# A change to a kernel

A Trainium2 kernel in Tile for eight cores. Each change is traced through the code before it is run; then its result is given, and at the end why.

## The inputs

From the reference program:

~~~python
D_MODEL = 1024
BATCH = 1
SEQ = 1024
DEPTH = 2
GRID_W = 64
CTX_LEN = 256
EPS = 1e-6
N_MOD = 6
A_HEADS = 8
A_KV_HEADS = 2
A_GROUP = A_HEADS // A_KV_HEADS
A_HEAD_DIM = 64
A_WIDTH = A_HEADS * A_HEAD_DIM
A_KV_WIDTH = A_KV_HEADS * A_HEAD_DIM
A_SCALE = A_HEAD_DIM ** -0.5
ROPE_THETA = 10000.0
ROPE_FREQS = A_HEAD_DIM // 4
Q_BLOCK = 128
B_GROUPS = 4
B_WIDTH = D_MODEL // 2
B_GROUP_DIM = B_WIDTH // B_GROUPS
POOL_WINDOWS = (2, 4, 8, 16)
EVEN_IN = A_WIDTH + 2 * A_KV_WIDTH + B_WIDTH
EVEN_OUT = A_WIDTH + B_WIDTH
C_HEADS = 16
C_HEAD_DIM = D_MODEL // C_HEADS
C_WIDTH = C_HEADS * C_HEAD_DIM
C_SCALE = C_HEAD_DIM ** -0.5
NA_ROWS_MAX = 8
NA_COLS = 16
N_GROUPS = 4
E_PER_GROUP = 8
N_EXPERTS = N_GROUPS * E_PER_GROUP
TOP_K = 2
D_EXPERT = D_MODEL // 2
MOE_BLOCK = 128
kernel_name = 'hybrid_gqa_pool_natten_hmoe_diffusion'
_drawn_inputs = setup_float32
def setup_float32(seed: int = 0) -> dict:
    key = jax.random.key(0)
    ks = iter(jax.random.split(key, 32))
    n_even = (DEPTH + 1) // 2
    n_odd = DEPTH // 2
    D = D_MODEL
    def nrm(shape, scale):
        return jax.random.normal(next(ks), shape, jnp.float32) * scale
    return {
        'x': nrm((BATCH, SEQ, D), 1.0),
        'c': nrm((BATCH, D), 1.0),
        'ctx': nrm((BATCH, CTX_LEN, D), 1.0),
        'c_ctx': nrm((D,), 1.0),
        'ada_w': nrm((DEPTH, D, N_MOD * D), 0.5 * D ** -0.5),
        'ada_b': nrm((DEPTH, N_MOD * D), 0.02),
        'norm_mix_g': 1.0 + nrm((DEPTH, D), 0.1),
        'norm_ffn_g': 1.0 + nrm((DEPTH, D), 0.1),
        'even_w_in': nrm((n_even, D, EVEN_IN), D ** -0.5),
        'even_w_out': nrm((n_even, EVEN_OUT, D), EVEN_OUT ** -0.5),
        'a_q_gain': 1.0 + nrm((n_even, A_HEAD_DIM), 0.1),
        'a_k_gain': 1.0 + nrm((n_even, A_HEAD_DIM), 0.1),
        'pool_w': nrm((n_even, B_GROUPS, B_GROUP_DIM, B_GROUP_DIM), B_GROUP_DIM ** -0.5),
        'pool_scale': 1.0 + nrm((n_even, B_WIDTH), 0.1),
        'odd_w_in': nrm((n_odd, D, 3 * C_WIDTH), D ** -0.5),
        'odd_w_out': nrm((n_odd, C_WIDTH, D), C_WIDTH ** -0.5),
        'na_rel_bias': nrm((n_odd, C_HEADS, 2 * NA_ROWS_MAX - 1, 2 * NA_COLS - 1), 0.5),
        'moe_w_group': nrm((DEPTH, D, N_GROUPS), D ** -0.5),
        'moe_b_group': nrm((DEPTH, N_GROUPS), 0.01),
        'moe_w_expert': nrm((DEPTH, D, N_EXPERTS), D ** -0.5),
        'moe_b_expert': nrm((DEPTH, N_EXPERTS), 0.01),
        'moe_w1': nrm((DEPTH, N_EXPERTS, D, D_EXPERT), D ** -0.5),
        'moe_w3': nrm((DEPTH, N_EXPERTS, D, D_EXPERT), D ** -0.5),
        'moe_w2': nrm((DEPTH, N_EXPERTS, D_EXPERT, D), D_EXPERT ** -0.5),
        'final_g': 1.0 + nrm((D,), 0.1),
    }
def setup_float32(seed=0):
    import zlib
    import numpy as np
    out = dict(_drawn_inputs(seed))
    spreads = {}
    factors = {'a_q_gain': 8.0,
     'a_k_gain': 8.0,
     'na_rel_bias': 4.161,
     'moe_b_group': 19.508,
     'moe_b_expert': 7.968}
    for name, (base, spread) in spreads.items():
        noise = np.random.default_rng([zlib.crc32(name.encode()), seed]).standard_normal(out[name].shape)
        drawn = base * np.exp(spread * noise) if base else spread * noise
        out[name] = jnp.asarray(drawn.astype(out[name].dtype))
    for name, factor in factors.items():
        out[name] = (out[name] * factor).astype(out[name].dtype)
    return out
def setup_inputs():
    return {k: jnp.asarray(v).astype(jnp.bfloat16) for k, v in setup_float32(0).items()}
~~~

## The kernel

This version passes the check below. Parts that the changes do not touch are left out, as marked.

~~~python
import contextlib
import numpy as np
import ml_dtypes
import concourse.bass as bass
from concourse import mybir
AF = mybir.ActivationFunctionType
OP = mybir.AluOpType
AX = mybir.AxisListType
F32, BF, F16 = mybir.dt.float32, mybir.dt.bfloat16, mybir.dt.float16
G8 = [list(range(8))]
NEG = -30000.0
BIG = 1.0e30
CAP = 32
EPS = 1e-6
def input_shard_spec():
    al = ("core_a", "core_b", "hbm")
    return {"ada_w": (None, None, al), "ada_b": (None, al)}
def _tables():
    blob = np.zeros((128, 800 + 6 * 128), np.float32)
    p = np.arange(128)
    blob[:, 0:128] = np.eye(128)
    blob[:, 128:256] = (p[:, None] // 64 == p[None, :] // 64)
# ... lines 23 to 62 left out
def kernel(tc, ins, outs):
    nc = tc.nc
    V, A, PE, PL, SY = nc.vector, nc.scalar, nc.tensor, nc.gpsimd, nc.sync
# ... lines 66 to 68 left out
    tab_d = nc.inline_tensor(tab_np, name="tabt")
    def allgather(dst, src, pat="R p f -> S p R f"):
        with tc.collective(replica_groups=G8, shared_outs=[dst], sems=1) as cc:
            inc = cc.remote_dma_broadcast_einops(dst, src, remote_sem=cc.sems[0], repeat=pat)
            cc.wait_inc(cc.sems[0], inc, acquire=[dst])
    def alltoall(dst, src, pat):
        with tc.collective(replica_groups=G8, shared_outs=[dst], sems=1) as cc:
            inc = cc.remote_dma_broadcast_einops(dst, src, remote_sem=cc.sems[0], rearrange=pat)
            cc.wait_inc(cc.sems[0], inc, acquire=[dst])
    def bulk(out, in_, gate=None):
        d = SY.dma_start(out=out, in_=in_)
        if gate is not None:
            after(d, gate)
        return d
    ET = mybir.EngineType
    def after(i, gate, sync=True):
        c = mybir.DependencyClass.Sync if sync else mybir.DependencyClass.NoSync
        tc.add_manual_dep(i.ins, gate.ins.name, mybir.DependencyInfo(c, mybir.DependencyReason.DATA), reason="order of the loads")
        return i
    cnt = [0]
    def evac(out, in_):
        cnt[0] += 1
        if cnt[0] % 2:
            V.tensor_copy(out, in_)
        else:
            A.copy(out, in_)
    with tc.tile_pool(name="per", bufs=1) as per, tc.tile_pool(name="wts", bufs=1) as wts, contextlib.ExitStack() as top0:
        top = top0.enter_context(contextlib.ExitStack())
        stack = top.enter_context(contextlib.ExitStack())
        A.preload_act_table_set("natural_log_exp_and_others")
        r8 = lambda a: a.flatten().rearrange("(k p) -> k p", p=128)
        vecc = per.tile([16, 128], BF, name="vecc")
        SY.dma_start(out=vecc[0:8, :], in_=r8(ins["c"][:]))
        SY.dma_start(out=vecc[8:16, :], in_=r8(ins["c_ctx"][:]))
        blob = per.tile([128, 1568], BF, name="blob")
        A.dma_start(out=blob[:], in_=blob_d[:])
        mx = top.enter_context(tc.tile_pool(name="mx0", bufs=1))
        mB = stack.enter_context(tc.tile_pool(name="mB", bufs=1))
        xa = mB.tile([128, 1024], BF, name="xa")
        A.dma_start(out=xa[:], in_=ins["x"][0, bass.ds(pid * 128, 128), :])
        xb = mB.tile([64, 1024], BF, name="xb")
        A.dma_start(out=xb[0:32, :], in_=ins["ctx"][0, bass.ds(pid * 32, 32), :])
        pl_ = (pid + 7) % 8
        pr_ = (pid + 1) % 8
        A.dma_start(out=xb[32:40, :], in_=ins["ctx"][0, bass.ds(pl_ * 32 + 24, 8), :])
        A.dma_start(out=xb[40:48, :], in_=ins["ctx"][0, bass.ds(pr_ * 32, 8), :])
        A.dma_start(out=xb[48:56, :], in_=ins["x"][0, bass.ds(pl_ * 128 + 120, 8), :])
        A.dma_start(out=xb[56:64, :], in_=ins["x"][0, bass.ds(pr_ * 128, 8), :])
        adab = per.tile([1, 2 * 768], BF, name="adab")
        SY.dma_start(out=adab[:], in_=ins["ada_b"][:].flatten().rearrange("(o n) -> o n", o=1))
        ebuf = lambda e: wts.tile([128, 12288], BF, name=f"ex{e}")
# ... lines 120 to 122 left out
        win = ebuf(3)[:, 0:10240].rearrange("p (k n) -> p k n", k=8)
        def load_win(a, b, gate=None):
            bulk(win[:, :, a:b], ins["even_w_in"][0, :, a:b].rearrange("(k p) n -> p k n", p=128), gate)
        load_win(512, 768)
        tab = mx.tile([128, 928], F32, name="tab")
        vec = per.tile([64, 128], BF, name="vec")
        PL.memset(vec[:], 0.0)
        PL.dma_start(out=vec[16:32, :], in_=r8(ins["norm_mix_g"][:]))
        PL.dma_start(out=vec[32:48, :], in_=r8(ins["norm_ffn_g"][:]))
        PL.dma_start(out=vec[48:56, :], in_=r8(ins["final_g"][:]))
        PL.dma_start(out=vec[56:60, :], in_=r8(ins["pool_scale"][:]))
        for i, nm in ((60, "a_q_gain"), (61, "a_k_gain")):
            PL.dma_start(out=vec[i:i + 1, :].rearrange("o (a d) -> o a d", a=2), in_=ins[nm][:].unsqueeze(1).to_broadcast([1, 2, 64]))
        PL.dma_start(out=tab[:], in_=tab_d[bass.ds(pid, 1)].rearrange("o p a -> p (o a)"))
        rope = tab[:, 0:256].rearrange("p (a t) -> p a t", a=2)
        pt = tab[:, 256:928]
        ident, bones, ones, permm = (blob[:, i * 128:(i + 1) * 128] for i in range(4))
# ... lines 140 to 142 left out
        id16 = per.tile([128, 128], F16, name="id16")
        V.tensor_copy(id16[:], ident)
        iota = per.tile([128, 32], F16, name="iota")
        V.tensor_scalar(iota[:], blob[:, 640:672], 1000.0, None, OP.add)
        vecT = per.tile([128, 64], F32, name="vecT")
        gsw = per.tile([128, 2], F32, name="gsw")
        sT = per.tile([128, 16], F16, name="sT")
        xres = per.tile([128, 8, 160], F32, name="xres")
        mods = [per.tile([128, 6, 8, 2], F32, name=f"mods{l}") for l in range(2)]
        wr = [per.tile([128, 8, 36], BF, name=f"wr{l}") for l in range(2)]
        wrb = [per.tile([1, 36], BF, name=f"wrb{l}") for l in range(2)]
        AA = [[per.tile([128, 8, 2], F32, name=f"A{l}{i}") for i in range(2)] for l in range(2)]
        def load_router(gate):
            pdma = lambda **kw: after(PL.dma_start(**kw), gate)
            pw_ = mx.tile([128, 4, 128], BF, name="pw")
            pdma(out=pw_[:], in_=ins["pool_w"][0].rearrange("g c d -> c g d"))
            for l in range(2):
                pdma(out=wr[l][:, :, 0:4], in_=ins["moe_w_group"][l].rearrange("(k p) n -> p k n", p=128))
                pdma(out=wr[l][:, :, 4:36], in_=ins["moe_w_expert"][l].rearrange("(k p) n -> p k n", p=128))
                pdma(out=wrb[l][:, 0:4], in_=ins["moe_b_group"][l:l + 1, :])
                pdma(out=wrb[l][:, 4:36], in_=ins["moe_b_expert"][l:l + 1, :])
            return pw_
        wout = [None, None]
        def load_wout(l, gate=None):
            w = wts.tile([128, 8, 1024], BF, name="wout")
            src = ins[("even_w_out", "odd_w_out")[l]][0]
            for h in range(2):
                bulk(w[:, h * 4:h * 4 + 4, :], src[h * 512:h * 512 + 512].rearrange("(c p) n -> p c n", p=128), gate)
            wout[l] = w
        def load_expert(l, e, gate=None):
            res = []
            t = ebuf(e)
            for i, (nm, k) in enumerate((("w1", 8), ("w3", 8), ("w2", 4))):
                w = t[:, i * 4096:i * 4096 + 4096].rearrange("p (k n) -> p k n", k=k)
                bulk(w, ins["moe_" + nm][l, bass.ds(pid + e * 8, 1)].rearrange("o (k p) f -> p (o k) f", p=128), gate)
                res.append(w)
            return res
        wodd = wts.tile([128, 8, 3, 128], BF, name="wodd")
        def ada_layer(l, aw, psp, sbp, mid=None):
            ps = psp.tile([128, 6, 2], F32, name="mm")
# ... lines 183 to 187 left out
            ml = sbp.tile([128, 12], F32, name="modl")
# ... lines 189 to 198 left out
        def rstd_of(src, T, psp, sbp, fast16):
            sq = sbp.tile([128, 8, T], BF, name="sq")
# ... lines 201 to 205 left out
            ss = psp.tile([128, T], F32, name="mm")
            for k in range(8):
                PE.matmul(ss[:], ones, sq[:, k, :], start=(k == 0), stop=(k == 7))
            r = sbp.tile([128, T], F32, name="rstd")
# ... lines 210 to 213 left out
        def norm_pre(src, T, psp, sbp, fast16=False):
            r = rstd_of(src, T, psp, sbp, fast16)
            t = sbp.tile([128, 8, T], F16, name="nmt")
            for (a, b, E) in ((0, 3, V), (6, 8, PL), (3, 6, V)):
                E.tensor_mul(t[:, a:b], src[:, a:b], r[:].unsqueeze(1).to_broadcast([128, b - a, T]))
            return t
        def norm_post(t, T, segs, Am, Bm, hp):
            h = hp.tile([128, 8, T], F16, name="nmh")
            for k in range(8):
                for (a, b, w) in segs:
                    if k % 4 != 3:
                        V.tensor_scalar(h[:, k, a:b], t[:, k, a:b], Am[:, k, w:w + 1], Bm[:, k, w:w + 1], OP.mult, OP.add)
                    else:
                        A.activation(h[:, k, a:b], t[:, k, a:b], AF.Identity, scale=Am[:, k, w:w + 1], bias=Bm[:, k, w:w + 1])
            return h
        def norm_mod(src, T, segs, Am, Bm, psp, sbp, hp=None):
            return norm_post(norm_pre(src, T, psp, sbp), T, segs, Am, Bm, hp or sbp)
        BT, BI = [], []
        def bias_tables(gate):
            rb = per.tile([30, 128], BF, name="rb")
            scr = nc.dram_tensor("scr_bias", [30, 64, 128], BF)
# ... lines 235 to 237 left out
            BT[:] = [per.tile([128, 16, 64], BF, name=f"BT{h}") for h in range(2)]
            BI[:] = [per.tile([128, 9, 64], BF, name=f"BI{h}") for h in range(2)]
# ... lines 240 to 250 left out
        if True:
            xT = mx.tile([128, 8, 192], BF, name="xT")
            Cq, Sq, Ck, Sk = (mx.tile([128, 128], F32, name=n) for n in ("Cq", "Sq", "Ck", "Sk"))
            man = tc.manual_schedule(engines={ET.PE, ET.DVE, ET.Activation})
            man.__enter__()
            with tc.tile_pool(name="psA", bufs=2, space=bass.MemoryType.PSUM) as psp:
                tv0 = psp.tile([128, 16], BF, name="tr")
                PE.transpose(tv0[:], vecc[:], ident[0:16, 0:16])
                cT = mx.tile([128, 16], F32, name="cT")
                V.tensor_copy(cT[:], tv0[:])
                sc1 = mx.tile([128, 16], F32, name="sc1")
# ... lines 262 to 265 left out
                for k2 in range(2):
                    ta = psp.tile([128, 4, 128], BF, name="tr")
                    tb = psp.tile([128, 4, 64], BF, name="tr2")
# ... lines 269 to 277 left out
                def gains():
                    tv = psp.tile([128, 64], BF, name="tr")
                    PE.transpose(tv[:], vec[:], ident[0:64, 0:64])
                    V.tensor_copy(vecT[:], tv[:])
                    gb = mx.tile([128, 2], BF, name="gb")
                    V.tensor_copy(gb[:], vecT[:, 60:62])
                    gp = psp.tile([128, 2], F32, name="mm")
# ... lines 285 to 294 left out
            qf = mx.tile([128, 4, 2, 128], F16, name="qf")
            qc = mx.tile([128, 4, 32], F16, name="qc")
            PL.memset(qf[:], 0.0)
            pay = mx.tile([128, 480], F16, name="pay")
            U = mx.tile([128, 4, 192], F32, name="U")
            KV = mx.tile([128, 8, 480], F16, name="KV")
            with tc.tile_pool(name="psB", bufs=1, space=bass.MemoryType.PSUM) as psp, tc.tile_pool(name="mT", bufs=1) as mT:
                own = slice(16, 176)
                vp = psp.tile([128, 256], F32, name="vp")
                kp = psp.tile([128, 160], F32, name="kp")
                for k in range(8):
                    PE.matmul(kp[:], win[:, k, 512:640], h0[:, k, own], start=(k == 0), stop=(k == 7))
                kraw = mT.tile([128, 160], F16, name="kraw")
                A.copy(kraw[:], kp[:])
                sqk = mT.tile([128, 160], BF, name="sqk")
                A.activation(sqk[:], kp[:], AF.Square)
                ssk = psp.tile([128, 2, 160], F32, name="ssk")
                kd = psp.tile([128, 2, 160], F32, name="kd")
                kpp = psp.tile([128, 2, 128], F32, name="kpp")
# ... lines 314 to 321 left out
                rk = mT.tile([128, 2, 160], F32, name="rk")
# ... lines 323 to 325 left out
                k1 = mT.tile([128, 2, 160], F32, name="k1")
                k2_ = mT.tile([128, 2, 128], F32, name="k2")
# ... lines 328 to 337 left out
                qp = psp.tile([128, 4, 256], F32, name="qp")
# ... lines 339 to 341 left out
                qraw = mT.tile([128, 4, 160], F16, name="qraw")
                A.copy(qraw[:], qp[:, :, 0:160])
                sqq = mT.tile([128, 4, 160], BF, name="sqq")
                A.activation(sqq[:], qp[:, :, 0:160], AF.Square)
                qpp = psp.tile([128, 4, 128], F32, name="kpp")
                PE.matmul(qpp[:], permm, qraw[:, :, 0:128], start=True, stop=True)
                rq = mT.tile([128, 4, 160], F32, name="rq")
                ssq = psp.tile([128, 2, 160], F32, name="kd")
                ssq2 = psp.tile([128, 2, 160], F32, name="ssk")
# ... lines 351 to 355 left out
                q1 = mT.tile([128, 4, 160], F32, name="q1")
                q2 = mT.tile([128, 4, 128], F32, name="q2")
# ... lines 358 to 365 left out
                up = psp.tile([128, 4, 256], F32, name="qp")
# ... lines 367 to 378 left out
            mC = stack.enter_context(tc.tile_pool(name="mC", bufs=1))
            mxb = stack.enter_context(tc.tile_pool(name="mx0b", bufs=2))
            S2 = mC.tile([128, 4, 192], F32, name="S2")
            S4 = mC.tile([128, 3, 192], F32, name="S4")
            pooled = mx.tile([128, 4, 160], F16, name="pooled")
            ptm = mC.tile([128, 4, 160], F32, name="ptm")
# ... lines 385 to 395 left out
            aT = mx.tile([128, 8, 160], F16, name="aT")
            aN = mx.tile([128, 8, 64], F16, name="aN")
            VC = mx.tile([128, 2, 128], F16, name="VC")
            with tc.tile_pool(name="psC", bufs=2, space=bass.MemoryType.PSUM) as psp:
                for i in range(2):
                    t = psp.tile([128, 128], F16, name="pt")
                    vct = mxb.tile([128, 4, 32], F16, name="vct")
# ... lines 403 to 412 left out
                def softmax(S, n):
                    ng = mxb.tile([128, 1], F32, name="ng")
                    V.tensor_reduce(ng[:], S, AX.X, OP.max, negate=True)
                    P = mxb.tile([128, 1280], F16, name="P")
                    rs = mxb.tile([128, 1], F32, name="rs")
                    A.activation(P[:, 0:n], S, AF.Exp, bias=ng[:], accum_out=rs[:])
                    V.reciprocal(rs[:], rs[:])
                    return P, rs
                def transp(P, nch):
                    PT = mxb.tile([128, 10, 128], F16, name="PT")
                    for a in range(0, nch, 8):
                        b = min(nch, a + 8)
                        tp = psp.tile([128, 8, 128], F16, name="pt")
                        for i in range(a, b):
                            PE.transpose(tp[:, i - a, :], P[:, i * 128:i * 128 + 128], id16[:])
                        evac(PT[:, a:b, :], tp[:, 0:b - a, :])
                    return PT
                for g in range(2):
                    ko = g * 160
                    vch = [KV[:, r, 352 + g * 64:416 + g * 64] for r in range(8)] + [VC[:, i, g * 64:g * 64 + 64] for i in range(2)]
                    for hd in range(4 * g, 4 * g + 4):
                        c = hd // 2
                        S = psp.tile([128, 1280], F32, name="S")
# ... lines 436 to 440 left out
                        PT = transp(P, 10)
                        o = psp.tile([128, 64], F32, name="pt")
# ... lines 443 to 445 left out
                    S = psp.tile([128, 1280], F32, name="S")
# ... lines 447 to 451 left out
                    PT = transp(P, 2)
                    o = psp.tile([128, 64], F32, name="pt")
# ... lines 454 to 457 left out
                for c in range(4):
                    t = psp.tile([128, 128], F16, name="pt")
                    PE.transpose(t[:], aN[:, 2 * c:2 * c + 2].rearrange("p a b -> p (a b)"), id16[:])
                    evac(aT[:, c, 0:128], t[:])
                for g in range(4):
                    m_ = psp.tile([128, 160], F32, name="pt")
# ... lines 464 to 466 left out
            with tc.tile_pool(name="psE", bufs=1, space=bass.MemoryType.PSUM) as psq:
                ada_layer(1, aw1, psq, mx)
            with tc.tile_pool(name="psD", bufs=4, space=bass.MemoryType.PSUM) as psp:
                for dc in range(8):
                    y = psp.tile([128, 160], F32, name="y")
                    for k in range(8):
                        PE.matmul(y[:], wout[0][:, k, dc * 128:dc * 128 + 128], aT[:, k, :], start=(k == 0), stop=(k == 7))
                    for (a, b, w) in ((0, 128, 0), (128, 160, 1)):
                        V.scalar_tensor_tensor(xres[:, dc, a:b], y[:, a:b], mods[0][:, 2, dc, w:w + 1], xT[:, dc, 16 + a:16 + b], OP.mult, OP.add)
        stack.close()
        top.close()
        def moe(l, T, xw, segs):
            nt, tp = (2, 80) if T == 160 else (1, 128)
            with tc.tile_pool(name=f"mo{l}", bufs=1) as mo, contextlib.ExitStack() as stack:
                gt = mo.tile([1, 1], F16, name="gt")
                SWT = mo.tile([128, 8, T], F16, name="SWT")
                XR = [mo.tile([128, 8, 2, 8, CAP], F16, name=f"XR{h}") for h in range(2)]
                with tc.tile_pool(name=f"psF{l}", bufs=2, space=bass.MemoryType.PSUM) as psp, tc.tile_pool(name=f"md{l}", bufs=1) as md, tc.tile_pool(name=f"mob{l}", bufs=2) as mob:
                    hN = md.tile([128, nt, 1024], F16, name="hN")
                    Sel = md.tile([128, nt, 4, 8, CAP], F16, name="Sel")
                    SelW = md.tile([128, nt, 4, 2, 8, 16], F16, name="SelW")
                    h2 = norm_mod(xres[:, :, 0:T], T, segs, AA[l][1], mods[l][:, 3], psp, md)
                    lg = psp.tile([128, nt, 36], F32, name="mm")
                    for j in range(nt):
                        for k in range(8):
                            PE.matmul(lg[0:tp, j, :], h2[:, k, j * tp:(j + 1) * tp], wr[l][:, k, :], start=(k == 0), stop=False)
                        PE.matmul(lg[0:tp, j, :], ones[0:1, 0:tp], wrb[l][0:1, :], start=False, stop=True)
                    L = md.tile([128, nt, 36], F32, name="L")
                    V.tensor_copy(L[0:tp], lg[0:tp])
                    for j in range(nt):
                        tr = psp.tile([128, 8, 128], F16, name="tr")
# ... lines 498 to 500 left out
                    def t_(n, name, dt=F32):
                        return md.tile([128, nt, n], dt, name=name)[0:tp]
                    Lq = L[0:tp]
                    gl, el = Lq[:, :, 0:4], Lq[:, :, 4:36]
                    b_ = lambda a, n: a.to_broadcast([tp, nt, n])
                    gm = t_(1, "gm")
                    V.tensor_reduce(gm, gl, AX.X, OP.max)
                    gd = t_(4, "gd")
                    V.tensor_sub(gd, gl, b_(gm, 4))
                    ge = t_(4, "ge")
                    A.activation(ge, gd, AF.Exp)
                    pen = t_(4, "pen")
                    V.tensor_scalar(pen, gd, 0.0, -BIG, OP.is_lt, OP.mult)
                    em = t_(32, "em")
                    V.tensor_add(em.rearrange("p j (g e) -> p j g e", g=4), el.rearrange("p j (g e) -> p j g e", g=4),
                                 pen.unsqueeze(3).to_broadcast([tp, nt, 4, 8]))
                    m1, m2, gs = t_(1, "m1"), t_(1, "m2"), t_(1, "gs")
                    V.tensor_reduce(m1, em, AX.X, OP.max)
                    e1, e2 = t_(32, "e1"), t_(32, "e2")
                    V.tensor_tensor(e1, em, b_(m1, 32), OP.is_equal)
                    em2 = t_(32, "em2")
                    V.scalar_tensor_tensor(em2, e1, -BIG, em, OP.mult, OP.add)
                    V.tensor_reduce(m2, em2, AX.X, OP.max)
                    V.tensor_tensor(e2, em2, b_(m2, 32), OP.is_equal)
                    M = t_(32, "M", BF)
                    V.tensor_add(M, e1, e2)
                    ps = psp.tile([128, nt, 32], F32, name="mm")
                    PE.matmul(ps[0:tp, 0, :], triu[0:tp, 0:tp], M[:, 0, :], start=True, stop=True)
                    if nt == 2:
                        PE.matmul(ps[0:tp, 1, :], triu[0:tp, 0:tp], M[:, 1, :], start=True, stop=False)
                        PE.matmul(ps[0:tp, 1, :], ones[0:tp, 0:tp], M[:, 0, :], start=False, stop=True)
                    posm = t_(32, "posm", F16)
                    V.scalar_tensor_tensor(posm, M, 1000.0, ps[0:tp], OP.mult, OP.add)
                    for j in range(nt):
                        for hh in range(2):
                            sl = slice(hh * 2, hh * 2 + 2)
                            V.tensor_tensor(Sel[0:tp, j, sl].rearrange("p a b c -> p (a b) c"),
                                            posm[:, j, hh * 16:hh * 16 + 16].unsqueeze(2).to_broadcast([tp, 16, CAP]),
                                            iota[0:tp].unsqueeze(1).to_broadcast([tp, 16, CAP]), OP.is_equal)
                    for hh in range(2):
                        XS = mob.tile([128, 8, 2, 8, CAP], F16, name="XS")
                        for k in range(8):
                            px = psp.tile([128, 2, 8, CAP], F32, name="px")
                            for j in range(nt):
                                PE.matmul(px[:].rearrange("p a b c -> p (a b c)"), hN[0:tp, j, k * 128:k * 128 + 128],
                                          Sel[0:tp, j, 2 * hh:2 * hh + 2].rearrange("p a b c -> p (a b c)"), start=(j == 0), stop=(j == nt - 1))
                            for a in range(2):
                                evac(XS[:, :, a, k, :], px[:, a])
                        alltoall(XR[hh][:].rearrange("p r a k c -> p r (a k c)"), XS[:].rearrange("p r a k c -> p r (a k c)"), "R p S f -> S p R f")
                    V.tensor_reduce(gs, ge, AX.X, OP.add)
                    dd, ed, w1_, w2_ = t_(1, "dd"), t_(1, "ed"), t_(1, "w1_"), t_(1, "w2_")
                    V.tensor_sub(dd, m2, m1)
                    A.activation(ed, dd, AF.Exp)
                    V.tensor_scalar(dd, ed, 1.0, None, OP.add)
# ... lines 555 to 557 left out
                    W = t_(32, "W")
                    V.tensor_mul(e1, e1, b_(w1_, 32))
                    V.tensor_mul(e2, e2, b_(w2_, 32))
                    V.tensor_add(W, e1, e2)
                    W16 = t_(32, "W16", F16)
                    V.tensor_copy(W16, W)
                    for j in range(nt):
                        for e in range(4):
                            PL.tensor_mul(SelW[0:tp, j, e].rearrange("p b s c -> p s b c"), Sel[0:tp, j, e].rearrange("p s (b c) -> p s b c", b=2),
                                          W16[:, j, e * 8:e * 8 + 8].unsqueeze(2).unsqueeze(3).to_broadcast([tp, 8, 2, 16]))
                    for e in range(4):
                        for b in range(2):
                            tr = psp.tile([128, T], F16, name="tr")
                            for j in range(nt):
                                PE.transpose(tr[:, j * tp:(j + 1) * tp], SelW[0:tp, j, e, b].rearrange("p s c -> p (s c)"), id16[0:tp, 0:tp])
                            V.tensor_copy(SWT[:, e * 2 + b, :], tr[:])
                xrg = PL.tensor_copy(gt[:], XR[1][0:1, 0, 0, 0, 0:1])
                for e in (2, 3) if l == 0 else ():
                    xw.append(load_expert(0, e, xrg))
                mex = stack.enter_context(tc.tile_pool(name=f"me{l}", bufs=1))
                mob = stack.enter_context(tc.tile_pool(name=f"mec{l}", bufs=2))
                YR = [mex.tile([128, 2, 1024], BF, name=f"YR{e}") for e in range(4)]
                with tc.tile_pool(name=f"psG{l}", bufs=2, space=bass.MemoryType.PSUM) as psp:
                    for e in range(4):
                        w1, w3, w2 = xw[e]
                        X = XR[e // 2]
                        hT = mob.tile([128, 4, 2, 128], BF, name="hT")
                        for fp in range(2):
                            p1 = psp.tile([128, 2, 256], F32, name="p1")
                            p3 = psp.tile([128, 2, 256], F32, name="p3")
                            for (pp, ww) in ((p1, w1), (p3, w3)):
                                for f in range(2):
                                    ff = fp * 2 + f
                                    for k in range(8):
                                        PE.matmul(pp[:, f], ww[:, k, ff * 128:ff * 128 + 128], X[:, :, e % 2, k, :].rearrange("p r (b c) -> p b r c", b=2), start=(k == 0), stop=(k == 7))
                            sg = mob.tile([128, 2, 256], F32, name="sg")
                            A.activation(sg[:], p1[:], AF.Silu)
                            V.tensor_mul(hT[:, fp * 2:fp * 2 + 2].rearrange("p f b s -> p f (b s)"), sg[:], p3[:])
                        YS = mob.tile([128, 2, 1024], BF, name="YS")
                        for b in range(2):
                            py = psp.tile([128, 1024], F32, name="py")
                            for n in range(2):
                                for f in range(4):
                                    PE.matmul(py[:, n * 512:n * 512 + 512], hT[:, f, b, :], w2[:, f, n * 512:n * 512 + 512], start=(f == 0), stop=(f == 3))
                            for n in range(2):
                                evac(YS[:, b, n * 512:n * 512 + 512], py[:, n * 512:n * 512 + 512])
                        alltoall(YR[e][:], YS[:], "R (S c) b f -> S (R c) b f")
                        if l == 0 and e < 2:
                            xw1.append(load_expert(1, e))
                with tc.tile_pool(name=f"psH{l}", bufs=4, space=bass.MemoryType.PSUM) as psp:
                    for dc in range(8):
                        y = psp.tile([128, T], F32, name="y")
                        for kk in range(8):
                            PE.matmul(y[:], YR[kk // 2][:, kk % 2, dc * 128:dc * 128 + 128], SWT[:, kk, :], start=(kk == 0), stop=(kk == 7))
                        for (a, b, w) in segs:
                            V.scalar_tensor_tensor(xres[:, dc, a:b], y[:, a:b], mods[l][:, 5, dc, w:w + 1], xres[:, dc, a:b], OP.mult, OP.add)
        xw1 = []
        moe(0, 160, xw0, [(0, 128, 0), (128, 160, 1)])
        with tc.tile_pool(name="mx1", bufs=1) as mx, tc.tile_pool(name="mx1b", bufs=2) as mxb:
            H = mx.tile([128, 8, 8, 160], F16, name="H")
            with tc.tile_pool(name="psI", bufs=2, space=bass.MemoryType.PSUM) as psp:
                h1 = norm_mod(xres[:], 160, [(0, 128, 0), (128, 160, 1)], AA[1][0], mods[1][:, 0], psp, mx)
            allgather(H[:].rearrange("p r k t -> p r (k t)"), h1[:].rearrange("p k t -> p (k t)"))
            HC = mx.tile([128, 8, 8, 32], F16, name="HC")
# ... lines 622 to 625 left out
            qT = mx.tile([128, 2, 1024], F16, name="qT")
            PL.memset(qT[0:64, 1, :], 0.0)
            PL.memset(qT[64:128, 0, :], 0.0)
            kT = mx.tile([128, 1280], F16, name="kT")
            vN = mx.tile([128, 10, 128], F16, name="vN")
            OT = mx.tile([128, 8, 128], F16, name="OT")
            aT = mx.tile([128, 8, 128], F16, name="aT1")
            with tc.tile_pool(name="psJ", bufs=2, space=bass.MemoryType.PSUM) as psp:
                for i in (1, 0):
                    for hh in range(2):
                        pq = psp.tile([128, 512], F32, name="pq")
# ... lines 637 to 643 left out
                    if i == 1:
                        pq = psp.tile([128, 256], F32, name="pq")
# ... lines 646 to 648 left out
                for t in range(10):
                    pv = psp.tile([128, 128], F32, name="pv")
# ... lines 651 to 654 left out
            with tc.tile_pool(name="psK", bufs=2, space=bass.MemoryType.PSUM) as psp:
                for b in range(8):
# ... lines 657 to 659 left out
                    o_sb = mxb.tile([128, 128], F16, name="o_sb")
                    for h in range(2):
# ... lines 662 to 664 left out
                        S = psp.tile([128, 1024], F32, name="S")
# ... lines 666 to 671 left out
                        mc = mxb.tile([128, 1], F32, name="mc")
                        V.tensor_reduce(mc[:], S[:, n0:n], AX.X, OP.max)
                        ng = mxb.tile([128, 1], F32, name="ng")
                        V.tensor_tensor_reduce(out=S[:, 0:nl], in0=S[:, 0:nl], in1=bt, scale=1.0, scalar=mc[:], op0=OP.add, op1=OP.max, accum_out=ng[:])
                        V.tensor_scalar(ng[:], ng[:], -1.0, None, OP.mult)
                        P = mxb.tile([128, 832], F16, name="P")
                        rs = mxb.tile([128, 1], F32, name="rs")
# ... lines 679 to 684 left out
                        tp = psp.tile([128, 7, 128], F16, name="tp")
                        PT = mxb.tile([128, 7, 128], F16, name="PT")
# ... lines 687 to 694 left out
                        o = psp.tile([128, 64], F32, name="o")
# ... lines 696 to 698 left out
                    t = psp.tile([128, 128], F16, name="o")
# ... lines 700 to 702 left out
            with tc.tile_pool(name="psL", bufs=4, space=bass.MemoryType.PSUM) as psp:
                for dc in range(8):
                    y = psp.tile([128, 128], F32, name="y")
# ... lines 706 to 709 left out
        with tc.tile_pool(name="fin", bufs=1) as fi, tc.tile_pool(name="psM", bufs=2, space=bass.MemoryType.PSUM) as psp:
            r = rstd_of(xres[:, :, 0:128], 128, psp, fi, False)
            xf = fi.tile([128, 8, 128], BF, name="xf")
            for k in range(8):
                V.scalar_tensor_tensor(xf[:, k, :], xres[:, k, 0:128], vecT[:, 48 + k:49 + k], r[:], OP.mult, OP.mult)
            on = fi.tile([128, 1024], BF, name="on")
            tr = psp.tile([128, 8, 128], BF, name="tr")
# ... lines 717 to 719 left out
            OA = fi.tile([128, 8, 1024], BF, name="OA")
# ... lines 721 to 723 left out
~~~

## The check

Each version is built for the chip and then run in the instruction-level simulator with its race detector on. The run must end, and the outputs must be finite and agree with the reference within bounds. A version can fail by a data race, a semaphore race, a deadlock, NaN or inf, wrong values, a read of memory that it has not written, or a refusal by the build. The simulator fills memory that was never written with NaN and refuses most reads of bytes that still belong to an earlier tile. Tile gives a tile its slot at its first write; tiles of one tag take their slots in the order in which the code first writes them, while other ready work may be reordered; a deadlock over slots is found when the kernel is built.

## Change 1, to the kernel above

~~~diff
--- before.py
+++ after.py
@@ -10,7 +10,7 @@
 G8 = [list(range(8))]
 NEG = -30000.0
 BIG = 1.0e30
-CAP = 32
+LIM = 32
 EPS = 1e-6
 def input_shard_spec():
     al = ("core_a", "core_b", "hbm")
@@ -475,17 +475,25 @@
                         V.scalar_tensor_tensor(xres[:, dc, a:b], y[:, a:b], mods[0][:, 2, dc, w:w + 1], xT[:, dc, 16 + a:16 + b], OP.mult, OP.add)
         stack.close()
         top.close()
-        def moe(l, T, xw, segs):
+        def moe(l, T, xw, segs, mid=None):
             nt, tp = (2, 80) if T == 160 else (1, 128)
             with tc.tile_pool(name=f"mo{l}", bufs=1) as mo, contextlib.ExitStack() as stack:
                 gt = mo.tile([1, 1], F16, name="gt")
                 SWT = mo.tile([128, 8, T], F16, name="SWT")
-                XR = [mo.tile([128, 8, 2, 8, CAP], F16, name=f"XR{h}") for h in range(2)]
-                with tc.tile_pool(name=f"psF{l}", bufs=2, space=bass.MemoryType.PSUM) as psp, tc.tile_pool(name=f"md{l}", bufs=1) as md, tc.tile_pool(name=f"mob{l}", bufs=2) as mob:
+                XR = [mo.tile([128, 8, 520], F16, name=f"XR{b}") for b in range(2)]
+                fl = mo.tile([128, 4], mybir.dt.int32, name="fl")
+                ovt = mo.tile([1, 34], mybir.dt.int32, name="ovt")
+                Wov = mo.tile([128, nt, 32], BF, name="Wov")
+                YS1 = [mo.tile([128, 1024], BF, name=f"YS1{e}") for e in range(4)]
+                for e in range(4):
+                    PL.memset(YS1[e][:], 0.0)
+                h2 = None
+                with tc.tile_pool(name=f"psF{l}", bufs=2, space=bass.MemoryType.PSUM) as psp, tc.tile_pool(name=f"md{l}", bufs=1) as md:
                     hN = md.tile([128, nt, 1024], F16, name="hN")
-                    Sel = md.tile([128, nt, 4, 8, CAP], F16, name="Sel")
-                    SelW = md.tile([128, nt, 4, 2, 8, 16], F16, name="SelW")
-                    h2 = norm_mod(xres[:, :, 0:T], T, segs, AA[l][1], mods[l][:, 3], psp, md)
+                    Sel = md.tile([128, nt, 2, 32, 16], F16, name="Sel")
+                    SelW = md.tile([128, nt, 2, 32, 16], F16, name="SelW")
+                    XS = [md.tile([128, 8, 520], F16, name=f"XS{b}") for b in range(2)]
+                    h2 = norm_mod(xres[:, :, 0:T], T, segs, AA[l][1], mods[l][:, 3], psp, md, hp=mo)
                     lg = psp.tile([128, nt, 36], F32, name="mm")
                     for j in range(nt):
                         for k in range(8):
@@ -503,22 +511,19 @@
                     Lq = L[0:tp]
                     gl, el = Lq[:, :, 0:4], Lq[:, :, 4:36]
                     b_ = lambda a, n: a.to_broadcast([tp, nt, n])
-                    gm = t_(1, "gm")
+                    gm, gd, ge, pen = t_(1, "gm"), t_(4, "gd"), t_(4, "ge"), t_(4, "pen")
+                    em, em2, e1, e2 = t_(32, "em"), t_(32, "em2"), t_(32, "e1"), t_(32, "e2")
+                    m1, m2, gs = t_(1, "m1"), t_(1, "m2"), t_(1, "gs")
+                    man = tc.manual_schedule(engines={ET.DVE})
+                    man.__enter__()
                     V.tensor_reduce(gm, gl, AX.X, OP.max)
-                    gd = t_(4, "gd")
                     V.tensor_sub(gd, gl, b_(gm, 4))
-                    ge = t_(4, "ge")
                     A.activation(ge, gd, AF.Exp)
-                    pen = t_(4, "pen")
                     V.tensor_scalar(pen, gd, 0.0, -BIG, OP.is_lt, OP.mult)
-                    em = t_(32, "em")
                     V.tensor_add(em.rearrange("p j (g e) -> p j g e", g=4), el.rearrange("p j (g e) -> p j g e", g=4),
                                  pen.unsqueeze(3).to_broadcast([tp, nt, 4, 8]))
-                    m1, m2, gs = t_(1, "m1"), t_(1, "m2"), t_(1, "gs")
                     V.tensor_reduce(m1, em, AX.X, OP.max)
-                    e1, e2 = t_(32, "e1"), t_(32, "e2")
                     V.tensor_tensor(e1, em, b_(m1, 32), OP.is_equal)
-                    em2 = t_(32, "em2")
                     V.scalar_tensor_tensor(em2, e1, -BIG, em, OP.mult, OP.add)
                     V.tensor_reduce(m2, em2, AX.X, OP.max)
                     V.tensor_tensor(e2, em2, b_(m2, 32), OP.is_equal)
@@ -529,24 +534,34 @@
                     if nt == 2:
                         PE.matmul(ps[0:tp, 1, :], triu[0:tp, 0:tp], M[:, 1, :], start=True, stop=False)
                         PE.matmul(ps[0:tp, 1, :], ones[0:tp, 0:tp], M[:, 0, :], start=False, stop=True)
+                    ct = psp.tile([128, 32], F32, name="ct", bufs=1)
+                    for j in range(nt):
+                        PE.matmul(ct[:], ones[0:tp, :], M[:, j, :], start=(j == 0), stop=(j == nt - 1))
                     posm = t_(32, "posm", F16)
                     V.scalar_tensor_tensor(posm, M, 1000.0, ps[0:tp], OP.mult, OP.add)
-                    for j in range(nt):
-                        for hh in range(2):
-                            sl = slice(hh * 2, hh * 2 + 2)
-                            V.tensor_tensor(Sel[0:tp, j, sl].rearrange("p a b c -> p (a b) c"),
-                                            posm[:, j, hh * 16:hh * 16 + 16].unsqueeze(2).to_broadcast([tp, 16, CAP]),
-                                            iota[0:tp].unsqueeze(1).to_broadcast([tp, 16, CAP]), OP.is_equal)
-                    for hh in range(2):
-                        XS = mob.tile([128, 8, 2, 8, CAP], F16, name="XS")
+                    def sel(E, b):
+                        for j in range(nt):
+                            E.tensor_tensor(Sel[0:tp, j, b], posm[:, j, :].unsqueeze(2).to_broadcast([tp, 32, 16]),
+                                            iota[0:tp, b * 16:b * 16 + 16].unsqueeze(1).to_broadcast([tp, 32, 16]), OP.is_equal)
+                    sel(V, 0)
+                    man.__exit__(None, None, None)
+                    A.copy(XS[0][:, :, 512:516].rearrange("p s e -> p e s"), ct[:].rearrange("p (e s) -> p e s", e=4))
+                    sel(V, 1)
+                    def dispatch(b):
                         for k in range(8):
-                            px = psp.tile([128, 2, 8, CAP], F32, name="px")
+                            px = psp.tile([128, 4, 8, 16], F32, name="px")
                             for j in range(nt):
                                 PE.matmul(px[:].rearrange("p a b c -> p (a b c)"), hN[0:tp, j, k * 128:k * 128 + 128],
-                                          Sel[0:tp, j, 2 * hh:2 * hh + 2].rearrange("p a b c -> p (a b c)"), start=(j == 0), stop=(j == nt - 1))
-                            for a in range(2):
-                                evac(XS[:, :, a, k, :], px[:, a])
-                        alltoall(XR[hh][:].rearrange("p r a k c -> p r (a k c)"), XS[:].rearrange("p r a k c -> p r (a k c)"), "R p S f -> S p R f")
+                                          Sel[0:tp, j, b].rearrange("p a c -> p (a c)"), start=(j == 0), stop=(j == nt - 1))
+                            evac(XS[b][:, :, 0:512].rearrange("p s (e k c) -> p k e s c", e=4, k=8)[:, k], px[:])
+                        alltoall(XR[b][:], XS[b][:], "R p S f -> S p R f")
+                    dispatch(0)
+                    if l == 0:
+                        PL.memset(XS[1][:, :, 512:520], 0.0)
+                    else:
+                        PL.memset(XS[1][:, :, 512:520], 0.0)
+                    PL.memset(XS[0][:, :, 516:520], 0.0)
+                    dispatch(1)
                     V.tensor_reduce(gs, ge, AX.X, OP.add)
                     dd, ed, w1_, w2_ = t_(1, "dd"), t_(1, "ed"), t_(1, "w1_"), t_(1, "w2_")
                     V.tensor_sub(dd, m2, m1)
@@ -561,58 +576,114 @@
                     V.tensor_add(W, e1, e2)
                     W16 = t_(32, "W16", F16)
                     V.tensor_copy(W16, W)
+                    V.scalar_tensor_tensor(Wov[0:tp], posm, 1000.0 + LIM - 0.5, W, OP.is_gt, OP.mult)
+                    ovm = t_(32, "ovm", BF)
+                    V.tensor_scalar(ovm, posm, 1000.0 + LIM - 0.5, None, OP.is_gt)
+                    oc = psp.tile([1, 32], F32, name="ct", bufs=1)
                     for j in range(nt):
+                        PE.matmul(oc[:], ones[0:tp, 0:1], ovm[:, j, :], start=(j == 0), stop=(j == nt - 1))
+                    ocs = md.tile([1, 34], F32, name="ocs")
+                    V.tensor_copy(ocs[:, 0:32], oc[:])
+                    V.tensor_reduce(ocs[:, 32:33], oc[:], AX.X, OP.add)
+                    V.tensor_copy(ovt[:, 0:33], ocs[:, 0:33])
+                    for b in range(2):
+                        for j in range(nt):
+                            PL.tensor_mul(SelW[0:tp, j, b], Sel[0:tp, j, b], W16[:, j, :].unsqueeze(2).to_broadcast([tp, 32, 16]))
                         for e in range(4):
-                            PL.tensor_mul(SelW[0:tp, j, e].rearrange("p b s c -> p s b c"), Sel[0:tp, j, e].rearrange("p s (b c) -> p s b c", b=2),
-                                          W16[:, j, e * 8:e * 8 + 8].unsqueeze(2).unsqueeze(3).to_broadcast([tp, 8, 2, 16]))
-                    for e in range(4):
-                        for b in range(2):
                             tr = psp.tile([128, T], F16, name="tr")
                             for j in range(nt):
-                                PE.transpose(tr[:, j * tp:(j + 1) * tp], SelW[0:tp, j, e, b].rearrange("p s c -> p (s c)"), id16[0:tp, 0:tp])
-                            V.tensor_copy(SWT[:, e * 2 + b, :], tr[:])
-                xrg = PL.tensor_copy(gt[:], XR[1][0:1, 0, 0, 0, 0:1])
-                for e in (2, 3) if l == 0 else ():
-                    xw.append(load_expert(0, e, xrg))
+                                PE.transpose(tr[:, j * tp:(j + 1) * tp], SelW[0:tp, j, b, e * 8:e * 8 + 8].rearrange("p s c -> p (s c)"), id16[0:tp, 0:tp])
+                            V.tensor_copy(SWT[:, b * 4 + e, :], tr[:])
                 mex = stack.enter_context(tc.tile_pool(name=f"me{l}", bufs=1))
                 mob = stack.enter_context(tc.tile_pool(name=f"mec{l}", bufs=2))
-                YR = [mex.tile([128, 2, 1024], BF, name=f"YR{e}") for e in range(4)]
+                xrg = PL.tensor_copy(gt[:], XR[1][0:1, 0, 0:1])
+                if mid:
+                    mid(xrg)
+                cm = mex.tile([128, 4], F32, name="cm")
+                V.tensor_reduce(cm[:], XR[0][:, :, 512:516].rearrange("p r e -> p e r"), AX.X, OP.max)
+                V.tensor_copy(fl[:], cm[:])
+                YR = [[mex.tile([128, 1024], BF, name=f"YR{b}{e}") for e in range(4)] for b in range(2)]
+                def block(e, b, YS, p1, p3, py):
+                    w1, w3, w2 = xw[e]
+                    X = XR[b][:, :, 0:512].rearrange("p r (e k c) -> p r e k c", e=4, k=8)
+                    for (pp, ww) in ((p1, w1), (p3, w3)):
+                        for f in range(4):
+                            for k in range(8):
+                                PE.matmul(pp[:, f], ww[:, k, f * 128:f * 128 + 128], X[:, :, e, k, :], start=(k == 0), stop=(k == 7))
+                    sg = mob.tile([128, 4, 128], F32, name="sg")
+                    A.activation(sg[:], p1[:], AF.Silu)
+                    hT = mob.tile([128, 4, 128], BF, name="hT")
+                    V.tensor_mul(hT[:], sg[:], p3[:])
+                    for n in range(2):
+                        for f in range(4):
+                            PE.matmul(py[:, n, :], hT[:, f, :], w2[:, f, n * 512:n * 512 + 512], start=(f == 0), stop=(f == 3))
+                    V.tensor_copy(YS[:, 0:512], py[:, 0])
+                    A.copy(YS[:, 512:1024], py[:, 1])
                 with tc.tile_pool(name=f"psG{l}", bufs=2, space=bass.MemoryType.PSUM) as psp:
+                    def tiles():
+                        return psp.tile([128, 4, 128], F32, name="p1"), psp.tile([128, 4, 128], F32, name="p3"), psp.tile([128, 2, 512], F32, name="py")
                     for e in range(4):
-                        w1, w3, w2 = xw[e]
-                        X = XR[e // 2]
-                        hT = mob.tile([128, 4, 2, 128], BF, name="hT")
-                        for fp in range(2):
-                            p1 = psp.tile([128, 2, 256], F32, name="p1")
-                            p3 = psp.tile([128, 2, 256], F32, name="p3")
-                            for (pp, ww) in ((p1, w1), (p3, w3)):
-                                for f in range(2):
-                                    ff = fp * 2 + f
-                                    for k in range(8):
-                                        PE.matmul(pp[:, f], ww[:, k, ff * 128:ff * 128 + 128], X[:, :, e % 2, k, :].rearrange("p r (b c) -> p b r c", b=2), start=(k == 0), stop=(k == 7))
-                            sg = mob.tile([128, 2, 256], F32, name="sg")
-                            A.activation(sg[:], p1[:], AF.Silu)
-                            V.tensor_mul(hT[:, fp * 2:fp * 2 + 2].rearrange("p f b s -> p f (b s)"), sg[:], p3[:])
-                        YS = mob.tile([128, 2, 1024], BF, name="YS")
-                        for b in range(2):
-                            py = psp.tile([128, 1024], F32, name="py")
-                            for n in range(2):
-                                for f in range(4):
-                                    PE.matmul(py[:, n * 512:n * 512 + 512], hT[:, f, b, :], w2[:, f, n * 512:n * 512 + 512], start=(f == 0), stop=(f == 3))
-                            for n in range(2):
-                                evac(YS[:, b, n * 512:n * 512 + 512], py[:, n * 512:n * 512 + 512])
-                        alltoall(YR[e][:], YS[:], "R (S c) b f -> S (R c) b f")
+                        YS = mob.tile([128, 1024], BF, name="YS")
+                        block(e, 0, YS, *tiles())
+                        alltoall(YR[0][e][:], YS[:], "R (S c) f -> S (R c) f")
+                    for e in range(4):
+                        n = nc.values_load(fl[0:1, e:e + 1], engines=[ET.PE, ET.DVE, ET.Activation], min_val=0, max_val=T)
+                        tt = tiles()
+                        with tc.If(n > 16):
+                            block(e, 1, YS1[e], *tt)
+                        alltoall(YR[1][e][:], YS1[e][:], "R (S c) f -> S (R c) f")
                         if l == 0 and e < 2:
                             xw1.append(load_expert(1, e))
+                def add(dc, y, segs=segs):
+                    for (a, b, w) in segs:
+                        V.scalar_tensor_tensor(xres[:, dc, a:b], y[:, a:b], mods[l][:, 5, dc, w:w + 1], xres[:, dc, a:b], OP.mult, OP.add)
                 with tc.tile_pool(name=f"psH{l}", bufs=4, space=bass.MemoryType.PSUM) as psp:
-                    for dc in range(8):
-                        y = psp.tile([128, T], F32, name="y")
-                        for kk in range(8):
-                            PE.matmul(y[:], YR[kk // 2][:, kk % 2, dc * 128:dc * 128 + 128], SWT[:, kk, :], start=(kk == 0), stop=(kk == 7))
-                        for (a, b, w) in segs:
-                            V.scalar_tensor_tensor(xres[:, dc, a:b], y[:, a:b], mods[l][:, 5, dc, w:w + 1], xres[:, dc, a:b], OP.mult, OP.add)
+                    for b in range(2):
+                        for dc in range(8):
+                            y = psp.tile([128, T], F32, name="y")
+                            for e in range(4):
+                                PE.matmul(y[:], YR[b][e][:, dc * 128:dc * 128 + 128], SWT[:, b * 4 + e, :], start=(e == 0), stop=(e == 3))
+                            add(dc, y)
+                stack.close()
+                fallback(l, T, nt, tp, segs, h2, ovt, Wov)
+        def fallback(l, T, nt, tp, segs, h2, ovt, Wov):
+            with tc.tile_pool(name=f"fb{l}", bufs=1) as fb, tc.tile_pool(name=f"psN{l}", bufs=1, space=bass.MemoryType.PSUM) as psp:
+                tot = nc.values_load(ovt[0:1, 32:33], min_val=0, max_val=2 * T)
+                wa = fb.tile([128, 8, 128], BF, name="wa")
+                wb = fb.tile([128, 8, 128], BF, name="wb")
+                wc = fb.tile([128, 1024], BF, name="wc")
+                wv = fb.tile([128, nt, 128], BF, name="wv")
+                sg = fb.tile([128, T], F32, name="sg")
+                hw = fb.tile([128, T], BF, name="hw")
+                pw_, pa, pb = (psp.tile([128, T], F32, name=n) for n in ("pw", "pa", "pb"))
+                py = [psp.tile([128, T], F32, name=f"py{i}") for i in range(2)]
+                with tc.If(tot > 0):
+                    with tc.For_i(0, 32, 1) as e:
+                        ce = nc.values_load(ovt[0:1, bass.ds(e, 1)], min_val=0, max_val=2 * T)
+                        with tc.If(ce > 0):
+                            for j in range(nt):
+                                V.tensor_copy(wv[0:tp, j, :], Wov[0:tp, j, bass.ds(e, 1)].to_broadcast([tp, 128]))
+                                PE.matmul(pw_[:, j * tp:(j + 1) * tp], wv[0:tp, j, :], ident[0:tp, 0:tp], start=True, stop=True)
+                            for f in range(4):
+                                cols = slice(f * 128, f * 128 + 128)
+                                SY.dma_start(out=wa[:], in_=ins["moe_w1"][l, bass.ds(e, 1), :, cols].rearrange("o (k p) f -> p (o k) f", p=128))
+                                SY.dma_start(out=wb[:], in_=ins["moe_w3"][l, bass.ds(e, 1), :, cols].rearrange("o (k p) f -> p (o k) f", p=128))
+                                SY.dma_start(out=wc[:], in_=ins["moe_w2"][l, bass.ds(e, 1), cols, :].rearrange("o p n -> p (o n)"))
+                                for (pp, ww) in ((pa, wa), (pb, wb)):
+                                    for k in range(8):
+                                        PE.matmul(pp[:], ww[:, k, :], h2[:, k, :], start=(k == 0), stop=(k == 7))
+                                A.activation(sg[:], pa[:], AF.Silu)
+                                V.tensor_mul(sg[:], sg[:], pb[:])
+                                V.tensor_mul(hw[:], sg[:], pw_[:])
+                                for dc in range(8):
+                                    PE.matmul(py[dc % 2][:], wc[:, dc * 128:dc * 128 + 128], hw[:], start=True, stop=True)
+                                    for (a, b, w) in segs:
+                                        V.scalar_tensor_tensor(xres[:, dc, a:b], py[dc % 2][:, a:b], mods[l][:, 5, dc, w:w + 1], xres[:, dc, a:b], OP.mult, OP.add)
         xw1 = []
-        moe(0, 160, xw0, [(0, 128, 0), (128, 160, 1)])
+        def mid0(g):
+            for e in (2, 3):
+                xw0.append(load_expert(0, e, g))
+        moe(0, 160, xw0, [(0, 128, 0), (128, 160, 1)], mid0)
         with tc.tile_pool(name="mx1", bufs=1) as mx, tc.tile_pool(name="mx1b", bufs=2) as mxb:
             H = mx.tile([128, 8, 8, 160], F16, name="H")
             with tc.tile_pool(name="psI", bufs=2, space=bass.MemoryType.PSUM) as psp:
~~~

### Trace

**Step 1. The diff in order.**
- `CAP` becomes `LIM`, still 32.
- `moe` gains `mid`. `XR` becomes two `[128, 8, 520]` F16 tiles, one per 16-slot block. New in `mo`: `fl`, `ovt`, `Wov`, `YS1`, and `h2` through `hp=mo`.
- `Sel`, `SelW` become `[128, nt, 2, 32, 16]`. `XS` becomes two named tiles in `md`.
- Routing tiles are declared earlier, and a manual DVE schedule surrounds the routing.
- New PSUM tag `ct` (bufs=1), used for `ct` and `oc`. `sel(E, b)` builds one block.
- `A.copy` puts counts into `XS[0]` columns 512:516. `dispatch(b)` fills 0:512 and sends 520. Memsets cover `XS[1]` 512:520 and `XS[0]` 516:520.
- Overflow weights `Wov` and counts `ocs`, `ovt` are new. `SWT` is indexed `b * 4 + e`.
- Expert loop: block 0 always, block 1 under `tc.If(n > 16)`. `YR` becomes 2 by 4 tiles. The combine runs in two passes of four matmuls.
- `fallback` adds a loop over 32 experts under `If`. `mid0` issues the loads of experts 2 and 3.

**Step 2. The rename.** Every printed `CAP` is in a replaced line. `LIM` is read in the two threshold lines only. `_tables` is partly left out, so a use there cannot be seen.

**Step 3. PSUM of `psF`.** `mm` takes 2 banks, `tr` 2 (8·128·2 = 2048 bytes), `px` 2 (4·8·16·4 = 2048), `ct` 1: 7 of 8. The `ss` tile of `rstd_of` shares `mm`. `psG`: `p1` is 2048 bytes, `p3` 2048, `py` 4096, each twice: 2 + 2 + 4 = 8. `psN`: five single tiles. All fit.

**Step 4. Selection and counts.** `posm` is 1000 + position for chosen entries, exact in F16 up to 2048. Block 0 compares with `iota[0:tp, 0:16]`, block 1 with 16:32. `ct` has all 128 output partitions (`ones[0:tp, :]`) and holds per-expert totals. Its layout `(e s)` gives expert e·8 + s, which is core s's e-th expert, matching `pid + e * 8`. For l = 0 both j accumulate in one group; for l = 1 there is one matmul. The counts are small integers, exact in F16.

**Step 5. Who writes all of `XS[0]` before it is sent?** The send is `alltoall(XR[b][:], XS[b][:], "R p S f -> S p R f")`, which reads all 520 columns for each of 8 destinations. For b = 0 the writers before it are:
- `evac(XS[b][:, :, 0:512]...[:, k], px[:])`. Trip k = 0 writes k-slot 0 of four experts, k = 4 the middle one, k = 7 the last. Each covers 8·4·16 elements; eight trips fill 0:512.
- `A.copy(XS[0][:, :, 512:516]...)`, which fills 512:516.

Columns 516:520 remain. Their only writer is `PL.memset(XS[0][:, :, 516:520], 0.0)`, and it stands after `dispatch(0)`. In traced order the collective is the earlier access and the memset the later one, so Tile records write-after-read. The memset on the GpSimd queue therefore waits for the send; it cannot be scheduled ahead of it. No earlier line writes those bytes under the name `XS0`.

**Step 6. Could anything else have filled the four columns?** `XS` is created in `md`, which is opened inside `moe`, with `bufs=1` and one tile per name. The tile has no previous use under this name in the layer. Its bytes are either fresh, holding NaN in the simulator, or last held by tiles of pools that were closed, such as those in `mx0`. Per partition and destination, 4·2 = 8 bytes are sent unwritten; over 8 destinations that is 64 bytes on every one of 128 partitions. It happens on every core, in layer 0, on every schedule.

**Step 7. Does the pad matter to a result?** `block` reads `XR[b][:, :, 0:512]`, and `cm` reads 512:516. No printed line reads received columns 516:520, so no number depends on them. The send itself nevertheless reads them as its source, and that read is of never-written bytes or an earlier tile's bytes. The output stays untouched, but the read is a fault by the stated check.

**Step 8. `XS[1]`.** Both arms of `if l == 0` memset 512:520, before `dispatch(1)`, whose evacuations fill 0:512. This buffer is complete when sent.

**Step 9. Overflow.** `Wov[0:tp]` is written over all 32 columns, and only `0:tp` is read. `ocs[:, 0:33]` and `ovt[:, 0:33]` are written; column 33 is never read. `oc` reuses `ct` after the `A.copy` read, an edge that Tile tracks. `PL.tensor_mul` has SBUF operands only, legal because GpSimd cannot reach PSUM as the Trainium skill's PSUM page states.

**Step 10. Conditional block.** `YS1[e]` is zeroed by `PL.memset` at the start, so its send has written bytes when the `If` is not taken. `cm` takes the maximum over sources, so `n > 16` is true if any source has a 17th row. `tiles()` are written first inside the `If`, and each of them is read only there. `hT` and `sg` likewise stay within `block`. Each core decides separately, yet the alltoall stands outside the `If`, so every core takes part.

**Step 11. Combine.** `YR[b][e]` with `SWT[:, b * 4 + e, :]` covers 8 slices; each pass adds to `xres`. SelW rows are `(s c)` = 8·16 = 128, matching `S (R c)` of the returned rows.

**Step 12. Fallback.** `wv.T @ ident` broadcasts the token weight to 128 partitions. `hw` takes one PSUM input, `pw_`, and SBUF `sg`. `pw_` columns for j = 0 and 1 are separate groups with no accumulation, so clearing bits loses nothing. `h2` lives in `mo`, still open here. Addresses e = 0, 16, 31 stay within 32 columns.

**Step 13. Gate.** `xrg` reads `XR[1]` after the second exchange; `mid0` appends experts 2 and 3 before `block` reads `xw[2]`. The loads wait on a copy that needs none of them, so no cycle appears.

**Step 14. Weighing.** The fault met first is certain: the first `dispatch(0)` sends `XS[0]` columns 516:520 before their memset. The forecast is a refusal of that read as unwritten memory or bytes of an earlier tile. The remaining risks, an unseen `CAP` and the total space, are only possible.

Verdict before the run: it reads memory that it has not written, or goes out of bounds (chance of passing: 6 in 100).

### Result

The version read memory that it had not written, or went out of bounds.

~~~text
concourse.bass_interp.WorkerFailure: Worker process crashed during simulation: 1 (exit code 1), 2 (exit code 1), 5 (exit code 1), 8 (exit code 1)
Worker 1 raised RuntimeError: Attempt to read data for sbuf tensor XS0_1135 (id: 134) accessed memory that's potentially conflicting with
- P_905 (line 416, id: 116)
(The other workers' errors are in this exception's `raised`, and on stderr.)
~~~

## Trying a fix

Steps 5 and 6 found this fault. Worker 1's `XS0_1135` is `XS[0]`, sent by `dispatch(0)` before columns 516:520 are filled; `P_905`, line 416, is the softmax tile whose bytes lie beneath. The repair writes those columns before the send. `XS[1]` already has its memset first.

~~~diff
--- before.py
+++ after.py
@@ -556,4 +556,5 @@
                             evac(XS[b][:, :, 0:512].rearrange("p s (e k c) -> p k e s c", e=4, k=8)[:, k], px[:])
                         alltoall(XR[b][:], XS[b][:], "R p S f -> S p R f")
+                    PL.memset(XS[0][:, :, 516:520], 0.0)
                     dispatch(0)
                     if l == 0:
@@ -561,5 +562,4 @@
                     else:
                         PL.memset(XS[1][:, :, 512:520], 0.0)
-                    PL.memset(XS[0][:, :, 516:520], 0.0)
                     dispatch(1)
                     V.tensor_reduce(gs, ge, AX.X, OP.add)
~~~

Evacuations fill 0:512, the copy fills 512:516 and the moved memset fills 516:520, so the send reads only written bytes and waits for all three writers. The memset needs no other work, and it adds no tile or space. What remains is a fault that the early stop hid: the conditional block, the dynamic fallback loop or the values of the two-pass combine. These looked sound in the trace, so passing is more likely than not. Chance of passing: 82 in 100.

The patched version passed the check.

The pass confirms that writing 516:520 before `dispatch(0)` removes the refused read; the patched version was not run on a chip. The patch cures the fault: every byte of `XS[0]` is now written before it is sent. The send also has to wait for that memset, and nothing of the change is given up. `XS[1]` needs no mending. The output does not show which arms of the `If` blocks ran.

## Why change 1 failed

The rule, from the check's text: a version can fail by a read of memory that it has not written, and most reads of bytes that still belong to an earlier tile are refused; this send's read is among them, whether or not a result depends on the bytes. A whole-buffer send reads every column, pad included, and a write traced after it is ordered behind it.

Before the change `XS` had no pad: for each `hh`, the evacuations over every `k` and `a` filled the whole tile before its `alltoall`.

Only the checker objects: received columns 516:520 are never read, so stale pad bytes reach no result on a chip.

The trace in hindsight. The forecast was right, and by the real cause. Step 5 decided it by listing the writers of `XS[0]` before the send. Step 6 allowed for bytes of a closed pool's tile, and step 7 rightly found that no result depends on the pad. The open doubts of step 14, an unseen `CAP` and the total space, are settled: the failing version was built and reached simulation, and the patched version passed. The patched version keeps the code of steps 9 to 13 unchanged, and its pass meets no fault there, though the output does not show whether the fallback's inner loop ran.

To carry over. When a send buffer is widened with pad columns, list the writers of every column that stand in the code before the whole-buffer send; a memset traced after it is ordered behind that read, not ahead of it.
